# A change to a kernel

A Trainium2 kernel in Tile. Each change is traced through the code before it is run; then its result is given, and at the end why.

## The inputs

From the reference program:

~~~python
D_MODEL = 1024
BATCH = 1
SEQ = 512
DEPTH = 2
CHUNK = 64
Q_BLOCK = 128
RMS_EPS = 1e-6
ROPE_THETA = 500000.0
MLA_ROPE_THETA = 10000.0
MACARON_WEIGHT = 0.5
N_MOD = 9
D_FF = 2816
FOX_HEADS = 8
FOX_HD = 64
FOX_GATE_BIAS = 3.0
DSA_HEADS = 8
DSA_HD = 64
DSA_ROT = DSA_HD // 4
IDX_HEADS = 4
IDX_HD = 64
IDX_ROT = IDX_HD // 4
DSA_TOPK_MAX = 256
MLA_HEADS = 8
MLA_NOPE = 128
MLA_ROPE = 64
MLA_V = 128
MLA_Q_LORA = 384
MLA_KV_LORA = 256
MLA_DOWN = MLA_Q_LORA + MLA_KV_LORA + MLA_ROPE
HYB_SIZES = (FOX_HEADS * FOX_HD, FOX_HEADS * FOX_HD, FOX_HEADS * FOX_HD, FOX_HEADS,
             DSA_HEADS * DSA_HD, DSA_HEADS * DSA_HD, DSA_HEADS * DSA_HD,
             IDX_HEADS * IDX_HD, IDX_HEADS, IDX_HD)
HYB_IN = sum(HYB_SIZES)
HYB_OUT = FOX_HEADS * FOX_HD + DSA_HEADS * DSA_HD
N_EVEN = (DEPTH + 1) // 2
N_ODD = DEPTH // 2
D_FF_2 = 4 * D_MODEL
EPS = 1e-6
NEG_BIG = -1e30
M_HEADS = 4
M_DIM = D_MODEL // 16
M_WIDTH = M_HEADS * M_DIM
M_CONV = 4
M_CHUNK = 128
def setup_inputs(seed=0):
    out = dict(first_inputs(seed))
    for name, value in second_inputs(seed + 1).items():
        if name != "x":
            out[name + "_2"] = value
    return out
def setup_inputs(seed=0):
    import zlib
    import numpy as np
    out = dict(_drawn_inputs(seed))
    spreads = {}
    factors = {'norm_g': 5.083,
     'fox_b_f': 3.504,
     'mla_q_norm': 8.0,
     'mla_kv_norm': 8.0,
     'mlstm_norm_g_2': 8.0,
     'diff_q_norm_g_2': 7.515,
     'diff_k_norm_g_2': 7.57,
     'diff_subln_g_2': 4.37,
     'hgrn_lb_param_2': 3.283,
     'hgrn_norm_g_2': 8.0}
    for name, (base, spread) in spreads.items():
        noise = np.random.default_rng([zlib.crc32(name.encode()), seed]).standard_normal(out[name].shape)
        drawn = base * np.exp(spread * noise) if base else spread * noise
        out[name] = __import__('jax').numpy.asarray(drawn.astype(out[name].dtype))
    for name, factor in factors.items():
        out[name] = (out[name] * factor).astype(out[name].dtype)
    return out
~~~

## The kernel

This version passes the check below. Parts that the changes do not touch are left out, as marked.

~~~python
import math
from collections import deque
from contextlib import ExitStack
import numpy as np
import concourse.bass as bass
import concourse.tile as tile
from concourse import mybir
from concourse._compat import with_exitstack
F32 = mybir.dt.float32
F32R = mybir.dt.float32r
BF16 = mybir.dt.bfloat16
I32 = mybir.dt.int32
# ... lines 13 to 16 left out
PSUM = bass.MemoryType.PSUM
P = 128
S = 512
D = 1024
KD = D // P
NT = S // P
HALF = S // 2
FF = 2816
FF2 = 4096
EPS = 1e-6
# ... lines 27 to 89 left out
        for hi, lo, k0, kn, n in self.parts:
# ... lines 91 to 95 left out
        for hi, lo, k0, kn, n in self.parts:
# ... lines 97 to 101 left out
class Kern:
    def __init__(self, ctx, tc, A, out, upto=None):
        self.tc, self.nc, self.A, self.out, self.upto = tc, tc.nc, A, out, upto
        self.ctx = ctx
# ... lines 106 to 111 left out
        self.ps = pool("ps", space=PSUM)
        self.uid = 0
        self.pend = deque()
# ... lines 115 to 122 left out
    def nm(self, s="t"):
        self.uid += 1
        return f"{s}_{self.uid}"
    def pa(self, tag="a"):
        return self.ps.tile([P, 512], F32, tag=tag, name=self.nm("ps" + tag), bufs={"a": 5, "t": 2, "o": 1}[tag])
    def up_tile(self, tag, shape=(P, KD, S), dt=F32R):
        return self.up.tile(list(shape), dt, tag=tag, name=self.nm(tag))
    def ct(self, shape, dt=F32, name=None):
        return self.cp.tile(shape, dt, name=self.nm(name or "c"), tag=self.nm(name or "ct"))
    def act(self, out, in_, func, **k):
        i = None
        want = TABLE.get(func)
        if want is not None and want != self.table:
            i = self.nc.scalar.preload_act_table_set(want).ins
            for n in self.users:
                self.after(i, n)
            self.table, self.users, self.loader = want, [], i.name
        a = self.nc.scalar.activation(out, in_, func, **k)
        if want is not None:
            self.after(a.ins, self.loader)
            self.users.append(a.ins.name)
        return a
# ... lines 145 to 147 left out
    def add_w(self, key, src, kn, n, pieces=None, gap=False):
        per = max(1, PART // n)
# ... lines 150 to 168 left out
        self.plan.append(dict(kind="w", key=key, k0=0, kn=2 * len(blocks), n=n, src=[
            (2 * b, 2, 0, a.rearrange("(k p) n -> p k n", p=P)) for b, a in enumerate(blocks)]))
# ... lines 171 to 218 left out
    def get(self, key):
        ids = self.keys[key]
        while self.next_split <= ids[-1]:
            assert self._can_split(), (key, self.slots_used)
            self._split()
        w = Weights(0, 0)
        for i in ids:
            e = self.plan[i]
            w.parts.append((e["hi"], e["lo"], e["k0"], e["kn"], e["n"]))
        return w
    def rel(self, key):
        self.slots_used -= len(self.keys[key])
# ... lines 231 to 236 left out
    def flush(self):
        while self.pend:
            self.pend.popleft()()
    def mm(self, out, l, r, start, stop):
        self.nc.tensor.matmul(out, l, r, start=start, stop=stop)
# ... lines 242 to 245 left out
    def tr(self, out, in_):
        p = in_.shape[0]
        self.nc.tensor.transpose(out, in_, self.ident[:p, :p])
    def c(self, name):
        o, n = COLS[name]
        return self.cst[:, o:o + n]
    def ada_done(self, i, j, g, acc, row=False):
# ... lines 253 to 286 left out
        src = self.hT[:, j, half * HALF:(half + 1) * HALF]
# ... lines 288 to 308 left out
    def rstd(self, ps, dim, x, r, t, eps=EPS, dve=False):
        nc = self.nc
        if dve:
            nc.vector.tensor_scalar(x, ps, 1.0 / dim, eps, op0=ALU.mult, op1=ALU.add)
        b = dict(bias=self.eps) if eps else {}
        self.act(r, ps, AF.Ln, scale=1.0 / dim, **b)
        self.act(r, r, AF.Exp, scale=-0.5)
        self.act(t, r, AF.Square)
        if not dve:
            self.act(x, ps, AF.Identity, scale=1.0 / dim, **b)
        nc.vector.tensor_tensor(x, x, t, op=ALU.mult)
        nc.vector.scalar_tensor_tensor(r, x, -3.0, r, op0=ALU.add, op1=ALU.mult)
        return r
    def norm_fin(self, N, half, js=range(KD)):
        with self.tc.high_priority():
            self.norm_fin_(N, half, js)
    def norm_fin_(self, N, half, js):
        nc = self.nc
        assert N["n"][half] == KD
        sl = slice(half * HALF, (half + 1) * HALF)
# ... lines 329 to 349 left out
        for j in js:
            a = N["A"][:, j:j + 1]
            src = self.hT[:, j, sl]
# ... lines 353 to 362 left out
        if N["F"] is not None:
            r1 = nt("rstd")
            self.rstd(ps[:, :HALF], D, nt("nv"), r1, nt("nv"))
            for j in range(KD):
                src = self.hT[:, j, sl]
                nc.vector.scalar_tensor_tensor(src, src, N["F"][:, j:j + 1], r1, op0=ALU.mult, op1=ALU.mult)
    def u(self, k, t0=0, t1=S):
# ... lines 370 to 376 left out
    def proj(self, ps, w, c0, M, t0=0, t1=S, ks=range(KD)):
        for k in ks:
            self.mm3(ps[:M, t0:t1], w.at(k, c0, c0 + M), self.u(k, t0, t1), k == 0, k == KD - 1)
    def proj_tok(self, ps, w, n, t):
        for k in range(KD):
            self.mm3(ps[:, :n], self.u(k, t * P, (t + 1) * P), w.at(k, 0, n), k == 0, k == KD - 1)
    def out_group(self, key, nk, act, G, last, N):
        def run(w, c, dc, t0, t1):
            ps = self.pa("a" if (2 * c + dc) % 3 == 2 else "t")
            for k in range(nk):
                hi, lo = act(k)
                self.mm3(ps[:, t0:t1], w.at(k, dc * P, (dc + 1) * P), (hi[:, t0:t1], lo[:, t0:t1]),
# ... lines 389 to 397 stand in the diff
            for c in range(4):
                w = self.get(key + (c,))
                for dc in range(2):
                    yield lambda w=w, c=c, dc=dc: run(w, c, dc, 0, S)
                yield lambda c=c: self.rel(key + (c,))
# ... lines 403 to 410 left out
        for half in range(2):
# ... lines 412 to 420 left out
    def plan_ffn(self, i, jj, ada=()):
        A = self.A
        ada = [(a, k) for a in ada for k in range(KD)]
        st = dict(key=0, done=0)
        def mix():
# ... lines 426 to 430 left out
        for n in range(FF // 256):
# ... lines 432 to 436 left out
            if g is not None:
                f0, G = g * 8, (8, 8, 6)[g]
# ... lines 439 to 444 left out
        for k0 in (0, 4):
# ... lines 446 to 450 left out
    def run_ffn(self, i, jj, N, first=None):
        nc, tc = self.nc, self.tc
        with tc.tile_pool(name=self.nm("ffn"), bufs=1) as ph:
# ... lines 454 to 493 left out
            for n in range(FF // 256):
                unit(n)
                g = {4: 0, 8: 1, 10: 2}.get(n)
                if g is not None:
                    G = self.modv(i, 2 + 6 * jj)
# ... lines 499 to 502 left out
    def plan_mlp(self, l):
        A = self.A
# ... lines 505 to 510 left out
    def run_mlp(self, l, N):
        nc, tc = self.nc, self.tc
        with tc.tile_pool(name=self.nm("mlp"), bufs=1) as ph:
# ... lines 514 to 542 left out
            for n in range(FF2 // 256):
                unit(n)
                g = {4: 0, 8: 1, 12: 2, 15: 3}.get(n)
                if g is not None:
                    last = g == 3
# ... lines 548 to 551 left out
    def rope_tables(self, ph, pos, inv):
# ... lines 553 to 562 left out
        for bits in (8, 8, 8, None):
# ... lines 564 to 569 left out
            nc.vector.scalar_tensor_tensor(ang, n, -cst, ang, op0=ALU.mult, op1=ALU.add)
        lim = 3.1415925
        nc.vector.tensor_scalar(ang, ang, lim, -lim, op0=ALU.min, op1=ALU.max)
        self.act(Sn, ang, AF.Sin)
# ... lines 574 to 587 stand in the diff
        j = 0
        for i, f in enumerate(main):
            f()
            want = (i + 1) * m // n if n else m
            while j < want:
                side[j]()
                self.tick()
                j += 1
        while j < m:
            side[j]()
            self.tick()
            j += 1
    def transposes(self, e, PT, i):
        pt = self.pa("t")
# ... lines 602 to 608 left out
    def head_steps(self, T, soft, v, outrows, after, pb=2, getpt=None):
        st = {}
# ... lines 611 to 620 left out
    def pipeline(self, heads):
        out, prev = [], None
        for s, t, v in heads:
            if prev is None:
                out += [s[0], s[1], s[2], t[0], s[3], t[1]]
            else:
                pt, pv = prev
                out += [s[0], pt[2], s[1], pt[3], pv, s[2], t[0], s[3], t[1]]
            prev = (t, v)
        t, v = prev
        out += [t[2], t[3], v]
        return out
    def softmax(self, T, src, n, scale=1.0):
        nc = self.nc
        m = T("mx", 4, F32, (P, 1))
        nc.vector.tensor_reduce(m, src, op=ALU.max, axis=AX.X, negate=True)
# ... lines 637 to 642 left out
    def split_ps(self, T, ps, tag, bufs, out=None):
        hi, lo = out or (T(tag + "h", bufs, F32R), T(tag + "l", bufs, F32R))
        self.act(hi, ps, AF.Copy)
        self.nc.vector.tensor_tensor(lo, ps, hi.bitcast(F32), op=ALU.subtract)
        return hi, lo
    def plan_hybrid(self):
# ... lines 649 to 659 left out
        wo = self.A["hyb_w_out"][0]
# ... lines 661 to 673 left out
        for half in range(2):
# ... lines 675 to 679 left out
    def tok_groups(self, key, n, dst, c0):
        def g(t):
            if t == 0:
                self._wt = self.get(key)
            ps = self.pa("a")
            self.proj_tok(ps, self._wt, n, t)
            self.act(dst[:, t, c0:c0 + n], ps[:, :n], AF.Copy)
            if t == NT - 1:
                self.rel(key)
            self.tick()
        return [lambda t=t: g(t) for t in range(NT)]
    def chunk_group(self, key, fn):
        def g():
            w = self.get(key)
            ps = self.pa("a")
            self.proj(ps, w, 0, P)
            fn(ps)
            self.rel(key)
            self.tick()
        return g
    def run_hybrid(self, N):
        nc, tc = self.nc, self.tc
        assert not self.bg
        G = self.modv(0, 5)
        with tc.tile_pool(name="hyb", bufs=1) as ph:
# ... lines 705 to 709 left out
            iqs = [T("q", 2), T("k", 2)]
# ... lines 711 to 724 left out
            pt = self.pa("t")
            for t in range(NT):
                self.tr(pt[:, t * P:t * P + 76], sms[:76, t * P:(t + 1) * P])
            iw = T("iw", 1, F32, (P, NT, 4))
            nc.vector.tensor_scalar(iw, pt.rearrange("p (a b) -> p a b", b=P)[:, :, 72:76], 0.5, None, op0=ALU.mult)
            iqT = [T("L", 2), T("L", 2)]
            ikT = T("ik")
            ik2 = T("rs2")
            self.act(ik2[:64], sms[:64], AF.Copy)
# ... lines 734 to 742 stand in the diff
            def score(i, h):
                n = (i + 1) * P
                ps = self.pa("a")
                b = 64 * (h % 2)
                self.mm(ps[:, :n], iqT[h // 2][b:b + 64, i * P:(i + 1) * P], ikT[b:b + 64, :n], True, True)
                r = T("e", 4)
                self.act(r[:, :n], ps[:, :n], AF.Relu, scale=0.125)
# ... lines 750 to 763 left out
            qk = {}
            def fq(p):
                def f(ps):
                    qk["q", p] = T("q", 2)
                    self.act(qk["q", p], ps, AF.Copy, scale=0.125)
                return self.chunk_group(("fq", p), f)
            def fk(p):
                def f(ps):
                    qk["k", p] = T("k", 2)
                    self.act(qk["k", p], ps, AF.Copy)
# ... lines 774 to 780 left out
            mix = {}
            po = {}
# ... lines 783 to 795 left out
            def dsa_soft(h):
                def soft(i):
# ... lines 798 to 801 left out
                    if i == 0:
                        self.mm(ps[:, :n], self.identb, self.chunkb, False, True)
                        src = ps[:, :n]
                    else:
                        L = T("L", 2)
                        nc.vector.tensor_tensor(L[:, :n], ps[:, :n], M[:, i, :n], op=ALU.add)
                        src = L[:, :n]
# ... lines 809 to 812 left out
            def heads(p, soft, v, base):
                res = []
                for hh in range(2):
                    h = 2 * p + hh
                    def rows(hh=hh):
                        if hh == 0:
                            po["o"] = self.pa("o")
                        return po["o"][64 * hh:64 * hh + 64]
                    def after(hh=hh):
                        if hh == 1:
                            mix[base + p] = self.split_ps(T, po["o"], "mix", 6)
# ... lines 824 to 842 stand in the diff
                if p < 3:
                    main = [fq(p + 1), fk(p + 1)]
                    self.weave(main, heads(p, fox_soft, fv, 0))
                else:
                    side = heads(p, fox_soft, fv, 0)
                    k = len(side) // 2
                    for f in side[:k]:
# ... lines 850 to 854 left out
                    self.weave(self.tok_groups(("dv", 0), 256, dvt["v"], 0)
                               + self.tok_groups(("dv", 1), 256, dvt["v"], 256)
                               + [dq(0), dk(0)] + rope_steps(0), side[k:])
            dv = dvt["v"]
            N = N()
            for p in range(4):
                main = []
# ... lines 862 to 882 stand in the diff
        w, r = T("ra")[:n], T("rb")[:n]
        self.act(t, x, AF.Abs)
        self.act(t, t, AF.Exp, scale=-1.0)
        nc.vector.tensor_scalar(w, t, 1.0, None, op0=ALU.add)
        self.act(dst, w, AF.Ln)
        self.act(r, dst, AF.Exp, scale=-1.0)
        nc.vector.scalar_tensor_tensor(t, w, -1.0, t, op0=ALU.add, op1=ALU.subtract)
        nc.vector.tensor_tensor(t, t, r, op=ALU.mult)
        nc.vector.tensor_tensor(dst, dst, t, op=ALU.subtract)
        self.act(t, x, AF.Relu, scale=-1.0)
        nc.vector.tensor_tensor(dst, dst, t, op=ALU.add)
    def plan_mla(self):
        A = self.A
        wd, uq, ukv, wo = A["mla_w_down"][0], A["mla_w_uq"][0], A["mla_w_ukv"][0], A["mla_w_out"][0]
# ... lines 897 to 909 left out
    def run_mla(self, N):
        nc, tc = self.nc, self.tc
        G = self.modv(1, 5)
        with tc.tile_pool(name="mla", bufs=1) as ph:
# ... lines 914 to 921 left out
            def take(j, ps):
# ... lines 923 to 926 left out
                else:
                    sq = T("e", 4)
                    self.act(sq, ps, AF.Square)
                    nc.vector.tensor_tensor(acc, acc, sq, op=ALU.add)
            def apply(js, acc, dim, g):
# ... lines 932 to 938 stand in the diff
                    self.act(ch[:, j, :], v, AF.Copy)
                    nc.vector.tensor_tensor(cl[:, j, :], v, ch[:, j, :].bitcast(F32), op=ALU.subtract)
            for j in range(4):
                take(j, pss[j])
            w2 = self.get(("md", 2))
# ... lines 944 to 950 left out
            krs = T("rs")
            self.act(krs[:64], ps[:64], AF.Copy)
# ... lines 953 to 961 stand in the diff
            hd = {}
            g1 = self.up_tile("uh", (P, 2, 4, S))
            pts = self.up_tile("ul", (P, 2, NT, S), F32)
            def gq(h):
                def f():
                    w = self.get(("uq", h // 2))
                    ps = self.pa("a")
                    sub(ps, w, ((h % 2) * P, (h % 2) * P + P), 3, 0)
                    hd["qn", h] = T("qn", 4)
                    self.act(hd["qn", h], ps, AF.Copy)
                    self.tick()
                return f
            def gqr(p):
                def f():
                    w = self.get(("uq", p))
                    ps = self.pa("a")
                    sub(ps, w, (256, 384), 3, 0)
# ... lines 979 to 984 stand in the diff
            def gk(h):
                def f():
                    w = self.get(("ukv", h // 2))
                    ps = self.pa("a")
                    sub(ps, w, ((h % 2) * 256, (h % 2) * 256 + P), 2, 3)
                    hd["kn", h] = T("kn", 4)
                    nc.vector.tensor_copy(hd["kn", h], ps)
                    self.tick()
                return f
            def gv(p, t):
                def f():
                    w = self.get(("ukv", p))
                    if t == 0:
                        hd["v", p] = T("v", 2, F32, (P, NT, 256))
                    ps = self.pa("a")
                    for k in range(2):
                        self.mm3(ps[:, :256].rearrange("p (a b) -> p a b", b=P),
                                 (ch[:, 3 + k, t * P:(t + 1) * P], cl[:, 3 + k, t * P:(t + 1) * P]),
                                 w.at3(k, P, 256, 2, P), k == 0, k == 1)
                    self.act(hd["v", p][:, t, :], ps[:, :256], AF.Copy)
                    if t == NT - 1:
                        self.rel(("ukv", p))
                    self.tick()
# ... lines 1008 to 1014 stand in the diff
                def f(i):
                    n = (i + 1) * P
                    b = 64 * (h % 2)
                    ps = self.pa("a")
                    self.mm(ps[:, :n], hd["qn", h][:, i * P:n], hd["kn", h][:, :n], True, False)
                    self.mm(ps[:, i * P:n], self.identb, self.chunkb, False, False)
                    self.mm(ps[:, :n], hd["qr", h // 2][b:b + 64, i * P:n], kr[b:b + 64, :n], False, True)
                    e, rc = self.softmax(T, ps[:, :n], n, sc)
                    nc.vector.tensor_scalar(e[:, :n], e[:, :n], rc, None, op0=ALU.mult)
                    return e
                return f
            def heads(p):
                res = []
                for hh in range(2):
                    h = 2 * p + hh
                    def rows():
                        po["o"] = self.pa("o")
                        return po["o"]
                    def after(h=h):
# ... lines 1034 to 1047 stand in the diff
    def plan_mix2(self, l):
        w = self.A["w_in_2"][l]
        cols = lambda a, n: w[:, a:a + n]
        for key, a in (("hq", 2568), ("mq", 0), ("mk", 256), ("hf", 2824)):
            self.add_w((key, l), cols(a, 256), KD, 256)
        self.add_w(("mg", l), None, KD, 36, pieces=[(0, cols(1028, 4)), (32, cols(1024, 4))], gap=True)
        self.add_w(("hi", l), cols(3080, 256), KD, 256)
# ... lines 1055 to 1069 stand in the diff
            cc = slice(c * 256, (c + 1) * 256)
            self.add_rows(("wo2", l, 0, c), 256, [wo[0:256, cc], wo[768:1024, cc]])
        for c in range(4):
            self.add_w(("wo2", l, 1, c), wo[256:768, c * 256:(c + 1) * 256], 4, 256)
    def normblk(self, T, ps, mat, dim, gain, dst):
        nc = self.nc
        sq = T("nq", 2)
        self.act(sq, ps, AF.Square)
        def two():
            p2 = self.pa("t")
            self.mm(p2, self.c(mat), sq, True, True)
            self.rstd(p2, dim, T("ra"), sq, T("rb"))
            nc.vector.scalar_tensor_tensor(dst, ps, gain, sq, op0=ALU.mult, op1=ALU.mult)
        return two
    def split_sb(self, T, y, tags):
        hi, lo = (T(t, 4 if t == "hx" else 1, F32R) for t in tags)
        self.act(hi, y, AF.Copy)
        self.nc.vector.tensor_tensor(lo, y, hi.bitcast(F32), op=ALU.subtract)
        return hi, lo
# ... lines 1089 to 1092 left out
        self.act(t, t, AF.Exp, scale=-1.0)
        self.act(t, t, AF.Ln, bias=1.0)
        self.act(dst, ps, AF.Relu, scale=-1.0)
        nc.vector.tensor_tensor(t, t, dst, op=ALU.add)
        self.act(dst, t, AF.Exp, scale=-1.0)
        if times_x:
            nc.vector.tensor_tensor(dst, dst, ps, op=ALU.mult)
    def run_mix2(self, l, N):
        nc, tc = self.nc, self.tc
        with tc.tile_pool(name=f"mx{l}", bufs=1) as ph:
# ... lines 1103 to 1168 left out
            fx, sp, ig, t0 = T("e", 4)[:4], T("e", 4)[:4], T("e", 4)[:4], T("e", 4)[:4]
# ... lines 1170 to 1172 left out
            nF, g, Mr = fx, ig, t0
# ... lines 1174 to 1177 left out
            gs = T("gh", 1, F32R)
            gf = gs.bitcast(F32)
            nc.gpsimd.memset(gf, 0.0)
            self.act(gs[0:4], g, AF.Copy)
            nc.vector.tensor_tensor(gs[32:36], g, gf[0:4], op=ALU.subtract)
            hv, mv = T("hv", 1, F32, (P, NT, 256)), T("mv", 1, F32, (P, NT, 256))
# ... lines 1184 to 1196 stand in the diff
                    gate[x, c] = T("gate")
                    self.sigmoid(T, ps, gate[x, c], silu)
                return self.chunk_group((x, l, c), f)
            def hgrn(c):
# ... lines 1201 to 1244 left out
                def diag(t):
                    return t[:, 0:512].rearrange("p (t c) -> p t c", c=P)
                def tiles(a, b, sl):
                    ps = self.pa("a")
                    for t in range(NT):
                        self.mm(ps[:, t * P:(t + 1) * P], a[sl, t * P:(t + 1) * P], b[sl, t * P:(t + 1) * P], True, True)
                    return ps.rearrange("p (t c) -> p t c", c=P)
                def start_head(hh):
                    sl = slice(64 * hh, 64 * hh + 64)
                    AT = st["AT", hh] = T("PT", 2, F32, (P, NT * S))
# ... lines 1255 to 1269 left out
                def level(m):
                    d = T("hx", 4)
                    v = lambda t: t.rearrange("p (b m) -> p b m", m=2 * m)
                    B3 = v(B)
                    nc.vector.tensor_tensor(v(d), B3, B3[:, :, m - 1:m].to_broadcast([P, S // (2 * m), 2 * m]), op=ALU.subtract)
                    self.act(d, d, AF.Abs)
                    self.act(d, d, AF.Exp, scale=-1.0)
                    z = st["Z"] = T("hx", 4)
# ... lines 1278 to 1286 stand in the diff
                        self.mm(out[:, j * P:(j + 1) * P], v(j), AT[:, j * P:(j + 1) * P], j == 0, j == NT - 1)
                        if j < NT - 1:
                            w = (NT - 1 - j) * P
                            self.mm(out[:, (j + 1) * P:], v(j), AT[:, o:o + w], False, False)
                            o += w
                def pv(hh):
# ... lines 1293 to 1295 left out
                    if hh == 1:
                        st["y"] = T("nh")
                        st["n"] = self.normblk(T, po["o"], "blk", 64, self.hng[:, l:l + 1], st["y"])
                def fin():
                    st["n"]()
                    nc.vector.tensor_tensor(st["y"], st["y"], gate["hg", c], op=ALU.mult)
                    mix[2 + c] = self.split_sb(T, st["y"], (f"hq{c}", f"hk{c}"))
                steps = [base, big, lambda: start_head(0), lambda: start_head(1)]
                for m in LEVELS:
                    steps += [lambda m=m: level(m), lambda m=m: lvmm(m, 0), lambda m=m: lvmm(m, 1)]
                return steps + [lambda: pv(0), lambda: pv(1), fin]
            def ml_soft(h):
                def soft(i):
                    b = 64 * (h % 2)
                    n = (i + 1) * P
                    wdt = max(n, 256)
                    pg = self.pa("a")
                    self.mm(pg[:, :wdt], self.sel8[:, h:h + 1].to_broadcast([P, P]), gs[:, :wdt], True, False)
                    self.mm(pg[:, i * P:n], self.identb, self.causal, False, True)
# ... lines 1315 to 1326 left out
            def mlstm(p):
                res, st = [], {}
                for hh in range(2):
                    h = 2 * p + hh
                    def rows(hh=hh):
                        if hh == 0:
                            po["o"] = self.pa("o")
                        return po["o"][64 * hh:64 * hh + 64]
                    def after(hh=hh):
# ... lines 1336 to 1362 stand in the diff
                    es = []
                    for c in range(2):
                        b = 64 * c
                        ps = self.pa("a")
                        self.mm(ps[:, :n], qk["aq", h][b:b + 64, i * P:n], qk["ak", h][b:b + 64, :n], True, False)
                        self.mm(ps[:, i * P:n], self.identb, self.causal, False, True)
# ... lines 1369 to 1375 left out
            av = {}
            def diff(hs):
                res = []
                for h in hs:
                    def rows():
                        po["o"] = self.pa("o")
# ... lines 1382 to 1402 stand in the diff
        nc, tc, A = self.nc, self.tc, self.A
        dma = nc.sync.dma_start
        self.cst = self.ct([P, KEEP], name="cst")
        self.lv = {m: self.ct([P, P], U8, name="lv") for m in LEVELS}
# ... lines 1407 to 1410 left out
        self.hT = self.ct([P, KD, S], name="hT")
        self.mods = self.ct([P, 18, KD], name="mods")
        self.ropeC, self.ropeS = self.ct([P, S], name="rC"), self.ct([P, S], name="rS")
# ... lines 1414 to 1421 left out
        self.lp = tc.tile_pool(name="late", bufs=1)
        ph = self.lp.__enter__()
        sp = tc.tile_pool(name="start", bufs=1)
# ... lines 1425 to 1428 left out
        st = [ph.tile([P, P], F32, name=f"st{i}", tag=f"st{i}") for i in range(4)]
# ... lines 1430 to 1458 left out
        self.sg, self.qg, self.kg = VB[:, 113:115], VB[:, 115:117], VB[:, 117:119]
        self.mng, self.hng = VB[:, 119:121], VB[:, 121:123]
        self.conv = VC
        def rows_t(s_, V, a, b):
            pt = self.pa("t")
# ... lines 1464 to 1469 left out
        for t_ in range(NT):
            for g in range(2):
                pt = self.pa("a")
# ... lines 1473 to 1476 left out
        for half in range(2):
# ... lines 1478 to 1494 left out
        for js in ((), range(4)):
# ... lines 1496 to 1503 left out
        T = {}
# ... lines 1505 to 1580 left out
    def rope_again(self, pos, inv):
        nc, tc = self.nc, self.tc
        with tc.tile_pool(name=self.nm("rp"), bufs=1) as ph:
            p = ph.tile([P, S], F32, name=self.nm("pos"))
            if pos:
                i = ph.tile([P, S], I32, name=self.nm("posi"))
                nc.scalar.dma_start(i, self.A["positions"].to_broadcast([P, S]))
                nc.vector.tensor_copy(p, i)
# ... lines 1589 to 1608 stand in the diff
        self.plan_ffn(0, 0, [(0, 2), (0, 4), (0, 3), (0, 5), (0, 7), (0, 6), (0, 8)])
        if on("hyb"):
# ... lines 1611 to 1644 left out
            if on("mix0"):
                pass
# ... lines 1647 to 1656 stand in the diff
       'diff_k_norm_g_2', 'diff_lambda_2', 'diff_subln_g_2', 'hgrn_lb_param_2', 'hgrn_norm_g_2', 'w_out_2',
       'norm2_g_2', 'w_up_2', 'w_down_2']
@with_exitstack
def tile_block(ctx: ExitStack, tc, A, out, upto=None):
    Kern(ctx, tc, A, out, upto).run()
def kernel(**inputs):
# ... lines 1663 to 1666 left out
    for name in INS:
        a = np.ascontiguousarray(inputs[name])
        arrays[f"in_{name}_dram"] = a
        A[name] = nc.dram_tensor(f"in_{name}_dram", a.shape, mybir.dt.from_np(a.dtype), kind="ExternalInput").ap()
    arrays["in_const_dram"] = CONST
    A["const"] = nc.dram_tensor("in_const_dram", CONST.shape, F32, kind="ExternalInput").ap()
# ... lines 1673 to 1677 left out
~~~

## The check

Each version is built for the chip and then run in the instruction-level simulator with its race detector on. The run must end, and the outputs must be finite and agree with the reference within bounds. A version can fail by a data race, a semaphore race, a deadlock, NaN or inf, wrong values, a read of memory that it has not written, or a refusal by the build. The simulator fills memory that was never written with NaN and refuses most reads of bytes that still belong to an earlier tile. Tile gives a tile its slot at its first write; tiles of one tag take their slots in the order in which the code first writes them, while other ready work may be reordered; a deadlock over slots is found when the kernel is built.

## Change 1, to the kernel above

~~~diff
--- before.py
+++ after.py
@@ -389,9 +389,11 @@
                          k == 0, k == nk - 1)
             j = c * 2 + dc
             self.resid(ps[:, t0:t1], j, t0, t1, G)
-            if last and N is not None:
-                for half in range(2):
-                    if t0 <= half * HALF and (half + 1) * HALF <= t1:
+            for half in range(2):
+                if last and t0 <= half * HALF and (half + 1) * HALF <= t1:
+                    if N is None:
+                        self.stored(j, half)
+                    else:
                         self.norm_sq(N, j, half)
             self.tick()
         if not last:
@@ -574,14 +576,15 @@
         self.act(n, ang, AF.Sin, scale=0.5)
         self.act(n, n, AF.Square)
         nc.vector.tensor_scalar(C, n, -2.0, 1.0, op0=ALU.mult, op1=ALU.add)
-    def rope(self, T, src, dst, rot):
+    def rope(self, src, dst, rot):
         nc = self.nc
-        ps = self.pa("a")
-        a, b = T("ra"), T("rb")
-        nc.vector.tensor_tensor(b, src, self.ropeS, op=ALU.mult)
-        self.mm(ps, self.c(rot), b, True, True)
-        nc.gpsimd.tensor_tensor(a, src, self.ropeC, op=ALU.mult)
-        nc.vector.tensor_tensor(dst, ps, a, op=ALU.add)
+        nc.vector.tensor_tensor(dst, src, self.ropeS, op=ALU.mult)
+        nc.gpsimd.tensor_tensor(src, src, self.ropeC, op=ALU.mult)
+        def two():
+            ps = self.pa("a")
+            self.mm(ps, self.c(rot), dst, True, True)
+            nc.vector.tensor_tensor(dst, ps, src, op=ALU.add)
+        return two
     def weave(self, main, side):
         main, side = list(main), list(side)
         n, m = len(main), len(side)
@@ -734,9 +737,10 @@
             self.act(ik2[64:], sms[:64], AF.Copy)
             fv = T("fv", 1, F32, (P, NT, 512))
             main = self.tok_groups(("fv", 0), 256, fv, 0)
-            self.weave(main, [lambda: self.rope(T, iqs[0], iqT[0], "rot8"),
-                              lambda: self.rope(T, iqs[1], iqT[1], "rot8"),
-                              lambda: self.rope(T, ik2, ikT, "rot8")])
+            rot = []
+            ro = lambda src, dst: lambda: rot.append(self.rope(src, dst, "rot8"))
+            fin = lambda: rot.pop(0)()
+            self.weave(main, [ro(iqs[0], iqT[0]), ro(iqs[1], iqT[1]), fin, ro(ik2, ikT), fin, fin])
             sc = T("dv", 1, F32, (P, NT, S))
             M = T("M", 1, BF16, (P, NT, S))
             mx8 = T("mx8", 1, F32, (P, 8))
@@ -824,19 +828,20 @@
                     res.append(self.head_steps(T, soft(h), lambda j, h=h: v[:, j, h * 64:(h + 1) * 64], rows, after, 1))
                 return self.pipeline(res)
             def rope_steps(p):
-                return [lambda: self.rope(T, qk["dqs", p], qk["dq", p], "rot8"),
-                        lambda: self.rope(T, qk["dks", p], qk["dk", p], "rot8")]
+                return [lambda: qk["dqr", p](), lambda: qk["dkr", p]()]
             def dq(p):
                 def f(ps):
                     qk["dqs", p] = T("rs", 1)
                     self.act(qk["dqs", p], ps, AF.Copy, scale=0.125)
                     qk["dq", p] = T("q", 2)
+                    qk["dqr", p] = self.rope(qk["dqs", p], qk["dq", p], "rot8")
                 return self.chunk_group(("dq", p), f)
             def dk(p):
                 def f(ps):
                     qk["dks", p] = T("rs2", 1)
                     self.act(qk["dks", p], ps, AF.Copy)
                     qk["dk", p] = T("k", 2)
+                    qk["dkr", p] = self.rope(qk["dks", p], qk["dk", p], "rot8")
                 return self.chunk_group(("dk", p), f)
             dvt = {}
             for p in range(4):
@@ -862,21 +867,24 @@
                 if p < 3:
                     main += [dq(p + 1), dk(p + 1)] + rope_steps(p + 1)
                 if p < 2:
-                    main += [lambda c=c: self.wo_tile(("wo", 0, 0), c, lambda k: mix[k], G) for c in (2 * p, 2 * p + 1)]
+                    for c in (2 * p, 2 * p + 1):
+                        main += self.wo_tile(("wo", 0, 0), c, lambda k: mix[k], G)
                 self.weave(main,
                            heads(p, dsa_soft, dv, 4))
             for f in self.out_group(("wo", 0, 1), 4, lambda k: mix[4 + k], G, True, N):
                 f()
     def wo_tile(self, key, c, act, G):
-        w = self.get(key + (c,))
-        for dc in range(2):
+        def run(dc):
+            w = self.get(key + (c,))
             ps = self.pa("t")
             for k in range(4):
                 hi, lo = act(k)
                 self.mm3(ps, w.at(k, dc * P, (dc + 1) * P), (hi, lo), k == 0, k == 3)
             self.resid(ps, c * 2 + dc, 0, S, G)
             self.tick()
-        self.rel(key + (c,))
+            if dc == 1:
+                self.rel(key + (c,))
+        return [lambda: run(0), lambda: run(1)]
     def softplus_neg(self, T, x, t, dst):
         nc = self.nc
         n = x.shape[0]
@@ -932,7 +940,7 @@
                 ps = self.pa("o")
                 self.mm(ps, self.c("ones"), acc, True, True)
                 r = T("rb")
-                self.rstd(ps, dim, T("ra"), r, T("kr"))
+                self.rstd(ps, dim, T("ra"), r, T("e", 4))
                 for j in js:
                     v = T("e", 4)
                     nc.vector.scalar_tensor_tensor(v, cs[j], g[:, j - js[0]:j - js[0] + 1], r, op0=ALU.mult, op1=ALU.mult)
@@ -953,9 +961,9 @@
             self.act(krs[64:], ps[:64], AF.Copy)
             self.rel(("md", 2))
             self.tick()
+            kr = T("kr")
+            krr = self.rope(krs, kr, "rot32")
             apply([3, 4], acck, 256, self.kvg)
-            kr = T("kr")
-            self.rope(T, krs, kr, "rot32")
             def sub(ps, w, cols, ks, j0):
                 for k in range(ks):
                     self.mm3(ps, w.at(k, *cols), (ch[:, j0 + k, :], cl[:, j0 + k, :]), k == 0, k == ks - 1)
@@ -979,6 +987,7 @@
                     hd["qrs", p] = T("rs")
                     self.act(hd["qrs", p], ps, AF.Copy)
                     hd["qr", p] = T("qr", 2)
+                    hd["r", p] = self.rope(hd["qrs", p], hd["qr", p], "rot32")
                     self.rel(("uq", p))
                     self.tick()
                 return f
@@ -1008,7 +1017,7 @@
                 return f
             def groups(p):
                 return ([gq(2 * p), gq(2 * p + 1), gqr(p), gk(2 * p), gk(2 * p + 1),
-                         lambda: self.rope(T, hd["qrs", p], hd["qr", p], "rot32")] + [gv(p, t) for t in range(NT)])
+                         lambda: hd["r", p]()] + [gv(p, t) for t in range(NT)])
             mix, po = {}, {}
             sc = 192.0 ** -0.5
             def soft(h):
@@ -1034,14 +1043,15 @@
                         mix[h] = self.split_ps(T, po["o"], "mix", 4, (g1[:, 0, h], g1[:, 1, h]) if h < 4 else None)
                     res.append(self.head_steps(T, soft(h), lambda j, hh=hh, p=p: hd["v", p][:, j, hh * P:(hh + 1) * P], rows, after, getpt=lambda hh=hh: pts[:, hh]))
                 return self.pipeline(res)
-            for f in groups(0):
+            gs = groups(0)
+            for f in gs[:3] + [krr] + gs[3:]:
                 f()
             N = N()
             for p in range(4):
                 if p < 3:
                     main = groups(p + 1)
                 else:
-                    main = [lambda c=c: self.wo_tile(("wo", 1, 0), c, lambda k: mix[k], G) for c in range(4)]
+                    main = [f for c in range(4) for f in self.wo_tile(("wo", 1, 0), c, lambda k: mix[k], G)]
                 self.weave(main, heads(p))
             for f in self.out_group(("wo", 1, 1), 4, lambda k: mix[4 + k], G, True, N):
                 f()
@@ -1055,15 +1065,15 @@
         qk = lambda h: [self.add_w((x, l, h), cols(a + h * P, P), KD, P) for x, a in (("aq", 1032), ("ak", 1544))]
         one = lambda x, a, c: self.add_w((x, l, c), cols(a + c * P, P), KD, P)
         self.add_w(("mv", l), cols(512, 256), KD, 256)
+        qk(0)
         one("hg", 3336, 0)
-        qk(0)
+        qk(1)
         one("hg", 3336, 1)
-        qk(1)
         one("mo", 768, 0)
         self.add_w(("av", l, 0), cols(2056, 256), KD, 256)
         one("mo", 768, 1)
+        qk(2)
         self.add_w(("av", l, 1), cols(2312, 256), KD, 256)
-        qk(2)
         qk(3)
         wo = self.A["w_out_2"][l]
         for c in range(4):
@@ -1184,13 +1194,6 @@
             for f in self.tok_groups(("hi", l), 256, hv, 0):
                 f()
             mcol = T("mcol", 1, F32, (P, NT, 8))
-            pt = self.pa("t")
-            for t in range(NT):
-                for i, r in enumerate((Mr, sp)):
-                    self.tr(pt[:, t * 8 + 4 * i:t * 8 + 4 * i + 4], r[:, t * P:(t + 1) * P])
-            ptv = pt[:, :32].rearrange("p (a b) -> p a b", b=8)
-            nc.vector.tensor_scalar(mcol[:, :, 0:4], ptv[:, :, 0:4], -1.0, None, op0=ALU.mult)
-            self.act(mcol[:, :, 4:8], ptv[:, :, 4:8], AF.Exp, scale=-1.0)
             mix, po, gate = {}, {}, {}
             def ggate(x, c, silu):
                 def f(ps):
@@ -1278,9 +1281,15 @@
                     for x, h in ((k, slice(0, m)), (q, slice(m, 2 * m))):
                         nc.vector.tensor_tensor(v(z)[:, :, h], v(x)[:, :, h], v(d)[:, :, h], op=ALU.mult)
                 def lvmm(m, hh):
-                    z = st["Z"]
-                    ps = tiles(z, z, slice(64 * hh, 64 * hh + 64))
-                    nc.vector.copy_predicated(diag(st["AT", hh]), self.lv[m][:, None, :].to_broadcast([P, NT, P]), ps)
+                    sl = slice(64 * hh, 64 * hh + 64)
+                    z, ps = st["Z"], self.pa("a")
+                    sec = lambda x: x.rearrange("p (b m) -> p b m", m=2 * m)[:, :, m:]
+                    for t in range(NT):
+                        zt = z[sl, t * P:(t + 1) * P]
+                        self.mm(ps[:, t * 64:(t + 1) * 64].rearrange("p (b m) -> p b m", m=m), zt, sec(zt), True, True)
+                    at = st["AT", hh][:, 0:512].rearrange("p (t b m) -> p t b m", t=NT, m=2 * m)[:, :, :, m:]
+                    mask = sec(self.lv[m])[:, None].to_broadcast([P, NT, 64 // m, m])
+                    nc.vector.copy_predicated(at, mask, ps[:, 0:256].rearrange("p (t b m) -> p t b m", t=NT, m=m))
                 def pvs(out, v, AT):
                     o = 512
                     for j in range(NT):
@@ -1336,27 +1345,31 @@
                         if hh == 1:
                             st["y"] = T("nh")
                             st["n"] = self.normblk(T, po["o"], "blk", 64, self.mng[:, l:l + 1], st["y"])
+                            self.pend += [lambda: None, fin]
                     res.append(self.head_steps(T, ml_soft(h), lambda j, h=h: mv[:, j, h * 64:(h + 1) * 64], rows, after))
                 def fin():
                     st["n"]()
                     nc.vector.tensor_tensor(st["y"], st["y"], gate["mo", p], op=ALU.mult)
                     mix[p] = self.split_sb(T, st["y"], (f"mqk{p}", f"mqk{2 + p}"))
-                return self.pipeline(res) + [fin]
+                return res
             qk = {}
             def aqk(x, h):
                 st = {}
                 def f(ps):
                     st["y"] = T("as", 2)
                     st["n"] = self.normblk(T, ps, "blk", 64, (self.qg if x == "aq" else self.kg)[:, l:l + 1], st["y"])
+                def r():
+                    qk[x, h] = T(x, 2)
+                    st["r"] = self.rope(st["y"], qk[x, h], "rot8")
                 def g():
                     st["n"]()
-                def r():
-                    qk[x, h] = T(x, 2)
-                    self.rope(T, st["y"], qk[x, h], "rot8")
-                return self.chunk_group((x, l, h), f), g, r
-            def aqks(h):
+                    if h < 2:
+                        r()
+                return self.chunk_group((x, l, h), f), g, lambda: st["r"](), r
+            def aqks(h, *mid):
+                mid = list(mid)
                 q, k = aqk("aq", h), aqk("ak", h)
-                return [q[0], k[0], q[1], k[1], q[2], k[2]]
+                return [q[0], k[0], q[1], k[1]] + mid + [q[3], k[3]] * (h >= 2) + [q[2], k[2]]
             def df_soft(h):
                 def soft(i):
                     n = (i + 1) * P
@@ -1382,21 +1395,47 @@
                         return po["o"]
                     def after(h=h):
                         y = T("nh")
-                        self.normblk(T, po["o"], "ones", 128, self.sg[:, l:l + 1], y)()
-                        mix[4 + h] = self.split_sb(T, y, (("hB0", "hB1"), ("hx", "hx"), ("hq0", "hk0"), ("hq1", "hk1"))[h])
+                        n = self.normblk(T, po["o"], "ones", 128, self.sg[:, l:l + 1], y)
+                        def fin():
+                            n()
+                            mix[4 + h] = self.split_sb(T, y, (("hB0", "hB1"), ("hx", "hx"), ("hq0", "hk0"), ("hq1", "hk1"))[h])
+                        self.pend += [lambda: None, fin]
                     res.append(self.head_steps(T, df_soft(h), lambda j, h=h: av[h // 2][:, j, (h % 2) * P:(h % 2 + 1) * P], rows, after))
-                return self.pipeline(res)
-            self.weave(self.tok_groups(("mv", l), 256, mv, 0) + [ggate("hg", 0, True)] + aqks(0), hgrn(0))
-            self.weave([ggate("hg", 1, True)] + aqks(1), hgrn(1))
+                return res
+            mvs = self.tok_groups(("mv", l), 256, mv, 0)
+            for f in mvs[:2]:
+                f()
+            pt = self.pa("t")
+            for t in range(NT):
+                for i, r in enumerate((Mr, sp)):
+                    self.tr(pt[:, t * 8 + 4 * i:t * 8 + 4 * i + 4], r[:, t * P:(t + 1) * P])
+            ptv = pt[:, :32].rearrange("p (a b) -> p a b", b=8)
+            nc.vector.tensor_scalar(mcol[:, :, 0:4], ptv[:, :, 0:4], -1.0, None, op0=ALU.mult)
+            self.act(mcol[:, :, 4:8], ptv[:, :, 4:8], AF.Exp, scale=-1.0)
+            self.weave(mvs[2:] + aqks(0, ggate("hg", 0, True)), hgrn(0))
+            steps = self.pipeline(mlstm(0) + mlstm(1) + diff([0, 1]))
+            hg = hgrn(1)
+            fin = hg.pop()
+            hg[-1:] = [hg[-1], lambda: self.pend.extend([lambda: None, fin])]
+            side = hg[:-6] + [steps[0], hg[-6], hg[-5], steps[1], hg[-4], steps[2]] + hg[-3:]
+            q0, k0, q1, k1, gg, q2, k2 = aqks(1, ggate("hg", 1, True))
+            no = lambda: None
+            self.weave([q0, no, k0, q1, k1, gg, q2, k2, no], side)
             av[0] = T("hv", 1, F32, (P, NT, 256))
-            self.weave([ggate("mo", 0, False)] + self.tok_groups(("av", l, 0), 256, av[0], 0), mlstm(0))
-            self.weave([ggate("mo", 1, False)] + aqks(2)[:0], mlstm(1))
+            mo = self.tok_groups(("av", l, 0), 256, av[0], 0)
+            self.weave([ggate("mo", 0, False)] + mo, steps[3:22])
+            a2 = aqks(2)
+            self.weave([ggate("mo", 1, False)] + a2[:4], steps[22:41])
             av[1] = T("mv", 1, F32, (P, NT, 256))
-            self.weave(self.tok_groups(("av", l, 1), 256, av[1], 0) + aqks(2), diff([0, 1]))
+            self.weave(self.tok_groups(("av", l, 1), 256, av[1], 0) + a2[4:], steps[41:])
             N = N()
-            wo0 = lambda c: lambda: self.wo_tile(("wo2", l, 0), c, lambda k: mix[k], None)
-            self.weave(aqks(3) + [wo0(c) for c in range(4)], [])
-            self.weave([], diff([2, 3]))
+            wo = [f for c in range(4) for f in self.wo_tile(("wo2", l, 0), c, lambda k: mix[k], None)]
+            a3 = aqks(3)
+            self.weave(a3[:2] + wo[:2] + a3[2:4] + wo[2:4] + a3[4:6] + wo[4:5] + a3[6:], [])
+            self.weave(wo[5:7], self.pipeline(diff([2, 3])))
+            for f in wo[7:]:
+                f()
+            self.flush()
             for f in self.out_group(("wo2", l, 1), 4, lambda k: mix[4 + k], None, True, N):
                 f()
     def start(self):
@@ -1589,20 +1628,30 @@
             else:
                 nc.gpsimd.iota(p, pattern=[[1, S]], base=0, channel_multiplier=0, allow_small_or_imprecise_dtypes=True)
             self.rope_tables(ph, p, self.c(inv))
-    def store(self):
-        nc, tc = self.nc, self.tc
-        with tc.tile_pool(name="st", bufs=1) as ph:
-            for half in range(2):
-                for g in range(2):
-                    for t in (2 * half, 2 * half + 1):
-                        o = ph.tile([P, 512], F32, tag="o", name=self.nm("o"), bufs=8)
-                        pt = self.pa("a")
-                        for k in range(4):
-                            self.tr(pt[:, k * P:(k + 1) * P], self.hT[:, g * 4 + k, t * P:(t + 1) * P])
-                        (nc.vector.tensor_copy if t % 2 else lambda a, b: self.act(a, b, AF.Copy))(o, pt)
-                        nc.sync.dma_start(self.out[0, t * P:(t + 1) * P, g * 512:(g + 1) * 512], o)
+    def stored(self, j, half):
+        nc = self.nc
+        j0, n = (0, 4) if j < 4 else (j - j % 2, 2)
+        ts = (2 * half, 2 * half + 1)
+        def turn(js):
+            for t in ts:
+                if js[0] == j0:
+                    self.ot[t] = self.pa("a")
+                for k in js:
+                    self.tr(self.ot[t][:, (k - j0) * P:(k - j0 + 1) * P], self.hT[:, k, t * P:(t + 1) * P])
+        def out():
+            for t in ts:
+                o = self.op.tile([P, n * P], F32, tag=f"o{n}", name=self.nm("o"), bufs=4)
+                (nc.vector.tensor_copy if t % 2 else lambda a, b: self.act(a, b, AF.Copy))(o, self.ot[t][:, :n * P])
+                nc.sync.dma_start(self.out[0, t * P:(t + 1) * P, j0 * P:(j0 + n) * P], o)
+        if j < 4:
+            if j == 3:
+                self.pend += [lambda: None] * (half == 0) + [lambda: (turn(range(4)), out())]
+        elif j % 2 == 0:
+            self.pend += [lambda: None, lambda: turn([j])]
+        else:
+            self.pend += [lambda: None] * (j == 5) + [lambda: (turn([j]), out())]
     def run(self):
-        steps = self.upto
+        tc, steps = self.tc, self.upto
         stages = ["ffn00", "hyb", "ffn01", "ffn10", "mla", "ffn11", "mix0", "mlp0", "mix1", "mlp1"]
         n = len(stages) if steps is None else steps
         on = lambda s: stages.index(s) < n
@@ -1647,10 +1696,11 @@
         for l in range(2):
             if on(f"mix{l}"):
                 self.run_mix2(l, nxt(f"mlp{l}", lambda l=l: self.norm_begin(self.n2[l])))
+            if l == 1:
+                self.ot, self.op = {}, self.ctx.enter_context(tc.tile_pool(name="st", bufs=1))
             if on(f"mlp{l}"):
                 self.run_mlp(l, nxt("mix1", lambda: self.norm_begin(self.n1[1])) if l == 0 else (lambda: None))
         self.flush()
-        self.store()
 INS = ['x', 'c', 'positions', 'ada_w', 'ada_b', 'norm_g', 'ffn_w_gate', 'ffn_w_up', 'ffn_w_down', 'hyb_w_in',
        'fox_b_f', 'hyb_w_out', 'mla_w_down', 'mla_q_norm', 'mla_kv_norm', 'mla_w_uq', 'mla_w_ukv', 'mla_w_out',
        'final_g', 'norm1_g_2', 'w_in_2', 'mlstm_conv_w_2', 'mlstm_gate_b_2', 'mlstm_norm_g_2', 'diff_q_norm_g_2',
~~~

### Trace

1. Hunks in order.
   - `out_group` calls `stored` on the last group when N is None.
   - `rope` becomes two-phase and works in place on `src` and `dst`, without tags `ra`/`rb`.
   - Hybrid: `rot` queue, tags `q`, `k`, `L`, `rs`, `rs2`, `ik`.
   - `wo_tile` returns two closures.
   - MLA: the rstd temporary moves from tag `kr` to `e`; `krr` is delayed.
   - mix2: the weight plan is reordered, the `mcol` transposes move, `lvmm` writes 256 PSUM columns, the norms are deferred through `pend`, and the head pipelines are joined.
   - Output: `store` becomes `stored`, with tags `o4`/`o2`.

2. `rope`. DVE writes `dst = src*S`, then GpSimd overwrites `src`, both in SBUF. `two` multiplies `rot` by `dst` into an "a" bank, and the add overwrites `dst`. The overwrites follow recorded readers, and Tile orders those. The Trainium skill's PSUM page bars GpSimd from PSUM; every `src` here (`iqs`, `ik2`, `rs`, `rs2`, `as`) is an SBUF tile.

3. Hybrid order. `rot` gets r0, r1; `fin` pops r0; r2 is appended; the two last `fin` pop r1 and r2. All three destinations finish before `score`. For `dq(p+1)`, the first write of `q` comes earlier, but with two slots it needs only `dq(p-1)`, whose heads have been emitted.

4. `wo_tile`. `run(0)` and `run(1)` both call `get`; the second finds the key already split and returns the same parts. `rel` runs only at `dc == 1`, so the slots stay counted. Parameter `c` is bound per call.

5. MLA. Does `kr` still clash with apply's scratch? The scratch is now `T("e", 4)`, so the early `kr` survives. `gqr(0)` writes `T("rs")` while `krs` still waits for `krr`, later in code. If `rs` has one slot, that copy waits for `krr`'s add. `krr` needs one "a" bank; `gq(0)` and `gq(1)` free theirs and `gqr` holds one of five. It does not need `qrs`, so it is ready work and the wait ends.

6. Weight plan: mv, aq0, ak0, hg0, aq1, ak1, hg1, mo0, av0, mo1, aq2, ak2, av1, aq3, ak3, wo.
   - Use in weave 1: mv, q0, k0, `gg`. Weave 2: aq1, ak1, hg1. Then mo0, av0; mo1, `a2[:4]`; av1; `a3[:2]`; wo 0 to 7.
   - These match. `a2[4:]` and `a3[2:4]` get no weights.

7. `mcol`. `Mr` and `sp` are "e" tiles. `mvs[:2]` allocates no "e", and the reads come before the weaves. `steps[0]`, the first ml soft, comes after. `_wt` is not replaced between `mvs[1]` and `mvs[2]`.

8. `lvmm`, m=32: `sec(zt)` is [64,2,32] and the output is 64 columns. Four tiles fill columns 0 to 255, exactly what the copy reads, within one 2 KiB bank. `z` holds k in first halves and q in second halves, so a level's useful pairs have their column in the second half; keeping only `m:` columns drops none. Mask, data and target are all [128,4,64/m,m], three free dimensions. The fill of `lv` is left out, and the column choice rests on that block meaning.

9. Pipeline counts. Six heads give 6+5*9+3 = 54 steps.
   - `steps[0:3]` are s0 to s2 and need no PT slot, so hgrn's two `AT` tiles keep theirs. `steps[3]` is t0, after hgrn's `pv`.
   - mlstm(0) ends with pv at 19, mlstm(1) at 37, diff heads at 46 and 53.
   - `av[1] = T("mv")` comes after 37. Head 0 of diff finishes its softs at 40, so the third `aq` tile, at `a2[4:]`, finds slot 0 free.

10. Deferred `fin`. `hg.pop()` removes `fin`; `hg[-6:]` is level, lvmm, lvmm, pv, pv, extend. `gate["hg", 1]` is set by `gg` in the same weave. mlstm(0)'s `fin` needs `gate["mo", 0]`, built first in the next weave. All keys exist in time.

11. Gate slot. The body of `tick` is left out; with one pop per tick, the tick after `extend` takes the empty entry and `fin` waits. The next main step is `ggate("mo", 0)`: sigmoid writes `T("gate")`, and only its closing tick runs `fin`, which reads the `hg` gate.
    - With one gate slot, the Relu into `dst` waits for `fin`'s multiply.
    - `fin` needs `ra`, `rb`, a "t" bank and `nh`. It would be blocked only if sigmoid's own `t` had taken `ra`, `rb` or `nh`, since `t` is read again after `dst`.
    - The line that names `t`'s tag and the defaults of `T` are left out. With another tag, `fin` is ready work and clears the slot. This stays an open point, not a shown cycle.

12. Diff heads 2 and 3 reuse `hq0`/`hk0` and `hq1`/`hk1`, which hold mix[2] and mix[3], read until `wo[7]`. Head 2's split is emitted before `wo[7]`, so it waits for it. `wo[7]` needs a "t" bank; the norm's `p2` is released by rstd before the split, and head 3's transposes drain into PT. No path from `wo[7]` leads back to the split. Head 3's `fin` is emitted by `wo[7]`'s tick or by `flush`, before the second `out_group`.

13. The "o" bank. After pv at 19 the norm runs within two ticks, and the next `pa("o")` is at 28. After 37 comes 46, then 53. The last `fin` is popped by `a3`'s ticks.

14. `stored`. j=3 turns four blocks into an "a" bank and writes columns 0 to 511. j=4,5 give 512 to 767; j=6,7 give 768 to 1023. For each half, ts are 2*half and 2*half+1, so all 4 row blocks are covered. `pend` is FIFO, so turn([4]) allocates `ot` before turn([5]). Two banks are held between, out of five. hT is read after `resid`. `self.ot` and `self.op` are set before mlp1, and the closing `flush` drains the rest. The pool adds 4*2 KiB + 4*1 KiB = 12 KiB during mlp1; that total cannot be formed.

15. Weighing. Values, coverage and key order hold in the printed lines. The riskiest new access is the `mo` gate write emitted before the pending `fin`, with a build-time deadlock as its failure; the printed `fin` has no dependency on that gate, and only a hidden tag could create one. Next is the space for `st`. The forecast is a pass, with deadlock as the main alternative.

Verdict before the run: it passes the check (chance of passing: 63 in 100).

### Result

The version passed the check.

## Why change 1 passed

A near version failed with a data race:

~~~text
PsumBankConflict: PSUM bank conflict (core 0): PE WRITE(psa_3303_17536) and the earlier PE WRITE(psa_3303_17536) both use PSUM bank 7, partitions 0-31, and nothing orders them: the earlier instruction is PE instruction #10305 and engine PE is only synchronized with PE instructions through #10272. PSUM collision: two Tensor Engine matmuls from different row tiles (stationary operands at SBUF partitions 0 and 64, tiling mode 64x128) write the same PSUM bank quadrant (partitions 0-127 and 0-127) without ordering. The PE array runs different row tiles of one tiling mode concurrently; on trn2 this is NRT error 1004 (PSUM_COLLISION) at 4 or more fp32 columns per matmul and silently wrong sums at 1 [cut]
~~~

From that version to this one (the hunks that bear on the fault; 4 others are left out):

~~~diff
--- before.py
+++ after.py
@@ -1279,16 +1281,14 @@
                     for x, h in ((k, slice(0, m)), (q, slice(m, 2 * m))):
                         nc.vector.tensor_tensor(v(z)[:, :, h], v(x)[:, :, h], v(d)[:, :, h], op=ALU.mult)
-                def lvmm(m):
+                def lvmm(m, hh):
+                    sl = slice(64 * hh, 64 * hh + 64)
                     z, ps = st["Z"], self.pa("a")
                     sec = lambda x: x.rearrange("p (b m) -> p b m", m=2 * m)[:, :, m:]
                     for t in range(NT):
-                        for hh in range(2):
-                            zt = z[64 * hh:64 * hh + 64, t * P:(t + 1) * P]
-                            o = hh * 256 + t * 64
-                            self.mm(ps[:, o:o + 64].rearrange("p (b m) -> p b m", m=m), zt, sec(zt), True, True)
+                        zt = z[sl, t * P:(t + 1) * P]
+                        self.mm(ps[:, t * 64:(t + 1) * 64].rearrange("p (b m) -> p b m", m=m), zt, sec(zt), True, True)
+                    at = st["AT", hh][:, 0:512].rearrange("p (t b m) -> p t b m", t=NT, m=2 * m)[:, :, :, m:]
                     mask = sec(self.lv[m])[:, None].to_broadcast([P, NT, 64 // m, m])
-                    for hh in range(2):
-                        at = st["AT", hh][:, 0:512].rearrange("p (t b m) -> p t b m", t=NT, m=2 * m)[:, :, :, m:]
-                        nc.vector.copy_predicated(at, mask, ps[:, hh * 256:hh * 256 + 256].rearrange("p (t b m) -> p t b m", t=NT, m=m))
+                    nc.vector.copy_predicated(at, mask, ps[:, 0:256].rearrange("p (t b m) -> p t b m", t=NT, m=m))
                 def pvs(out, v, AT):
                     o = 512
@@ -1312,5 +1312,5 @@
                 steps = [base, big, lambda: start_head(0), lambda: start_head(1)]
                 for m in LEVELS:
-                    steps += [lambda m=m: level(m), lambda m=m: lvmm(m)]
+                    steps += [lambda m=m: level(m), lambda m=m: lvmm(m, 0), lambda m=m: lvmm(m, 1)]
                 return steps + [lambda: pv(0), lambda: pv(1), fin]
             def ml_soft(h):
~~~

The weak point is `lvmm`. Its matmuls take the stationary operand `zt` from partitions 0 or 64 of `z`, which are two row tiles of the array. The version holds because `lvmm(m, hh)` fixes `sl = slice(64 * hh, 64 * hh + 64)` for the whole call and takes its own `self.pa("a")`. All four matmuls into that bank are therefore one row tile. The other half gets another PSUM tile, and reuse of a bank follows the earlier tile's `copy_predicated`.

The near version looped `for hh in range(2)` inside one `ps`, at `o = hh * 256 + t * 64`. Its columns were disjoint (0 to 255 and 256 to 511), but the output partitions and bank were the same. The message names stationary operands at partitions 0 and 64, mode 64x128, writing one bank's quadrants unordered; the pair is likely two neighbouring `hh` matmuls.

The deciding rule comes from the message and from the Trainium skill's PSUM page: different row tiles may not access one bank at once, and software must order them. Tile's notes add that two TensorE instructions in a bank get queue order only, which does not cover row tiles, and that two live tiles never share a bank. The message puts error 1004 at 4 or more columns; a chip run of either version is not run.

The trace in hindsight. The forecast was right. The deciding place was step 8, which recounts correctly: four tiles of 64 columns, 0 to 255. It tests columns, shapes and the mask, yet never asks which row tiles write the bank, so the real risk stayed unexamined and step 15 named the `mo` gate write as the riskiest instead. Step 9's 6+5*9+3 = 54 and step 14's 8+4 = 12 KiB recount. Step 11 rested on the unseen body of `tick`, `sigmoid`'s tag and `T`'s defaults; the build shows no slot deadlock. Step 8's use of the unseen `lv` fill, and step 14's unformed space total for `st`, are settled by the pass in the check only.

To carry over. When matmuls with K of 64 are regrouped into a shared PSUM tile, list the start partition of each stationary operand per bank: operands at 0 and 64 that run in one tiling mode and write the same PSUM bank quadrant need separate PSUM tiles or a real ordering, even when their columns are disjoint.
